# A change to a kernel

A Trainium2 kernel in Tile. Each change is traced through the code before it is run; then its result is given, and at the end why.

## The inputs

From the reference program:

~~~python
D_MODEL = 1024
BATCH = 1
SEQ = 256
DEPTH = 2
D_FF = 2816
FFN_RES = 0.5
EPS = 1e-6
SSM_HEADS = 16
SSM_HEAD_DIM = 64
SSM_D = SSM_HEADS * SSM_HEAD_DIM
SSM_GROUPS = 4
SSM_STATE = 128
SSM_CONV = 4
SSM_CHUNK = 128
SSM_XBC = SSM_D + 2 * SSM_GROUPS * SSM_STATE
MLA_HEADS = 8
MLA_Q_RANK = 384
MLA_KV_RANK = 256
MLA_NOPE = 64
MLA_ROPE = 32
MLA_QK = MLA_NOPE + MLA_ROPE
MLA_V = 64
ROPE_THETA = 10000.0
SWA_Q_HEADS = 8
SWA_KV_HEADS = 2
SWA_HD = 64
SWA_WINDOW = 128
GLA_HEADS = 4
GLA_DK = 64
GLA_DV = 128
GLA_RANK = 16
GLA_TAU = 16.0
GLA_CHUNK = 64
Q_BLOCK = 128
IN_EVEN = SSM_D + SSM_XBC + SSM_HEADS + MLA_Q_RANK + MLA_KV_RANK + MLA_ROPE
OUT_EVEN = SSM_D + MLA_HEADS * MLA_V
IN_ODD = (SWA_Q_HEADS * SWA_HD + 2 * SWA_KV_HEADS * SWA_HD
          + 2 * GLA_HEADS * GLA_DK + GLA_HEADS * GLA_DV + GLA_RANK + GLA_HEADS * GLA_DV)
OUT_ODD = SWA_Q_HEADS * SWA_HD + GLA_HEADS * GLA_DV
N_EVEN = (DEPTH + 1) // 2
N_ODD = DEPTH // 2
_first_inputs = setup_inputs
~~~

The reference program's inputs, by name, type and shape:

~~~text
x: float32 [1, 256, 1024]
positions: int32 [1, 256]
pre_norm: float32 [2, 1024]
pre_w_gate: float32 [2, 1024, 2816]
pre_w_up: float32 [2, 1024, 2816]
pre_w_down: float32 [2, 2816, 1024]
mix_norm: float32 [2, 1024]
post_norm: float32 [2, 1024]
post_w_gate: float32 [2, 1024, 2816]
post_w_up: float32 [2, 1024, 2816]
post_w_down: float32 [2, 2816, 1024]
e_w_in: float32 [1, 1024, 3760]
e_conv_w: float32 [1, 4, 2048]
e_conv_b: float32 [1, 2048]
e_dt_bias: float32 [1, 16]
e_a_log: float32 [1, 16]
e_d_skip: float32 [1, 16]
e_ssm_norm: float32 [1, 1024]
e_q_a_norm: float32 [1, 384]
e_w_q_b: float32 [1, 384, 768]
e_kv_a_norm: float32 [1, 256]
e_w_kv_b: float32 [1, 256, 1024]
e_q_norm: float32 [1, 96]
e_k_norm: float32 [1, 96]
e_w_out: float32 [1, 1536, 1024]
o_w_in: float32 [1, 1024, 2320]
o_q_norm: float32 [1, 64]
o_k_norm: float32 [1, 64]
o_sinks: float32 [1, 8]
o_w_gate_b: float32 [1, 16, 256]
o_gate_bias: float32 [1, 256]
o_gla_norm: float32 [1, 128]
o_w_out: float32 [1, 1024, 1024]
~~~

## The kernel

This version passes the check below. Parts that the changes do not touch are left out, as marked.

~~~python
import numpy as np
import concourse.bass as bass
import concourse.tile as tile
from concourse import mybir
dt = mybir.dt
F32 = dt.float32
F32R = dt.float32r
BF16 = dt.bfloat16
I32 = dt.int32
AF = mybir.ActivationFunctionType
ALU = mybir.AluOpType
X = mybir.AxisListType.X
P = 128
S = 256
D = 1024
KT = D // P
FF = 2816
NF = FF // P
G0 = 4
LAG = 6
TURN = 8
EPS = 1e-6
BIG = 1e30
TWO_PI = 2.0 * np.pi
# ... lines 25 to 30 stand in the diff
               ("k_rope", 32), ("inv", 16), ("swa_q", 64), ("swa_k", 64), ("sinks", 8), ("gla", 128)):
    ROW[_n] = slice(_c, _c + _w)
    _c += _w
ROW_N = _c
SQ = {n: slice(i * P, (i + 1) * P) for i, n in enumerate(("ident", "u", "u64"))}
def two_pi_parts():
    parts, rest = [], TWO_PI
    for _ in range(3):
        m, e = np.frexp(rest)
        p = float(np.ldexp(np.floor(m * 4096), e - 12))
        parts.append(p)
        rest -= p
    return parts + [rest]
class Stream:
    def __init__(self, nc, pool, flat, raw_bufs, bufs):
        self.nc, self.pool, self.flat = nc, pool, flat
        self.raw_bufs, self.bufs = raw_bufs, bufs
        self.off = 0
        self.n = 0
    def load(self, widths):
        nc = self.nc
        res = []
        for i, x in enumerate(widths):
            raw = self.pool.tile([P, x], F32, tag="raw", name=f"raw{self.n}_{i}", bufs=self.raw_bufs)
            nc.sync.dma_start(out=raw, in_=self.flat[self.off:self.off + P * x].rearrange("(p w) -> p w", w=x))
# ... lines 56 to 62 stand in the diff
        return res
class Net:
    def __init__(self, tc, edge, big, sb, wp, ps, args):
        self.tc, self.nc = tc, tc.nc
        self.edge, self.big, self.sb, self.ps, self.args = edge, big, sb, ps, args
        self.st = Stream(self.nc, wp, args["w"], 4, 8)
        self.k = 0
# ... lines 70 to 72 left out
    def blk(self, shape, name, dtype=F32, grp="b"):
        size = int(np.prod(shape[1:])) * 4
        tag, bufs = next((t, n) for t, m, n in self.POOLS[grp] if size <= m)
        return self.big.tile(shape, dtype, tag=tag, name=f"{name}_{self.uid()}", bufs=bufs)
    def small(self, shape, name, dtype=F32, bufs=1):
        return self.sb.tile(shape, dtype, tag="s_" + name, name=f"{name}_{self.uid()}", bufs=bufs)
    def bank(self, shape, name):
        return self.ps.tile(shape, F32, tag="ps", name=f"p_{name}_{self.uid()}", bufs=4)
    def sbank(self, shape, name, grp="b"):
        return self.ps.tile(shape, F32, tag="p" + grp, name=f"m_{name}_{self.uid()}", bufs=2)
    tbank = sbank
    def transpose(self, out, in_):
        k = in_.shape[0]
        return self.nc.tensor.transpose(out, in_, self.ident[:k, :k])
    def order(self, later, earlier):
        self.tc.add_manual_dep(later.ins, earlier.ins.name,
                               mybir.DependencyInfo(mybir.DependencyClass.NoSync, mybir.DependencyReason.DATA), reason="order")
    def in_turn(self, run):
        for a, b in zip(run, run[1:]):
            self.order(b, a)
    POOLS = {"a": (("a4", 4096, 9),), "b": (("b1", 1024, 2), ("b2", 2048, 4), ("b4", 4096, 13))}
    def constants(self):
        nc, a = self.nc, self.args
        self.sq = self.sb.tile([P, 3 * P], F32, tag="sq", name="sq", bufs=1)
        nc.gpsimd.dma_start(out=self.sq, in_=a["sq"])
# ... lines 98 to 103 stand in the diff
        nc.gpsimd.dma_start(out=self.row, in_=a["row"].partition_broadcast(P))
        self.conv = self.small([P, 16, 5], "conv")
        nc.gpsimd.dma_start(out=self.conv, in_=a["conv"])
        kq = self.small([96, 2], "kq")
        nc.gpsimd.dma_start(out=kq, in_=a["kq"])
        self.wg = self.small([17, 256], "wg")
        nc.gpsimd.dma_start(out=self.wg, in_=a["wg"])
# ... lines 111 to 119 left out
        nc.scalar.copy(out=self.identb, in_=self.ident)
# ... lines 121 to 123 left out
        after = out_[:, 0]
# ... lines 125 to 136 left out
    def rope_tables(self):
# ... lines 138 to 149 left out
        for _ in range(2):
# ... lines 151 to 165 left out
        for nm, row in (("q", "q_rope"), ("k", "k_rope")):
            g = self.row[:, ROW[row]]
            cg = self.small([P, 2, 2, 16], "cg" + nm)
            sg = self.small([P, 2, 2, 16], "sg" + nm)
# ... lines 170 to 180 left out
    def split(self, hi, lo, src):
        self.nc.scalar.copy(out=hi, in_=src)
        self.nc.vector.tensor_tensor(out=lo, in0=src, in1=hi.bitcast(F32), op=ALU.subtract)
    def power(self, out, in_):
        self.pow = self.nc.gpsimd.tensor_tensor(out=out, in0=in_, in1=self.mhalf[:, :in_.shape[1]], op=ALU.pow)
# ... lines 186 to 188 left out
    def hk(hT, k):
        return hT[k // 2][:, k % 2, 0, :], hT[k // 2][:, k % 2, 1, :]
    def norm(self, x, t, g, hT):
        nc = self.nc
        ss = self.small([P, 4], "ss", bufs=2)
        junk = self.small([P, 512], "junk")
        for h in range(2):
            nc.scalar.activation(out=junk, in_=x[:, h * 512:(h + 1) * 512], func=AF.Square, scale=1.0 / 32,
                                 accum_out=ss[:, h:h + 1])
# ... lines 198 to 201 left out
        for h in range(2):
# ... lines 203 to 205 left out
            for j in range(4):
                last = self.transpose(tp[:, j, :], h_[:, h * 512 + j * P:h * 512 + (j + 1) * P])
# ... lines 208 to 213 left out
    def mm_tok(self, out, at, ks, t, w, first, last):
        mm = self.nc.tensor.matmul
        c = slice(t * P, (t + 1) * P)
        for i, k in enumerate(ks):
# ... lines 218 to 220 left out
            mm(out, ah, wh, start=first and i == 0, stop=False)
            mm(out, al, wh, start=False, stop=False)
            mm(out, ah, wl, start=False, stop=last and i == len(ks) - 1)
    def in_tok(self, out, hT, t, w, n, per):
        for s, (hi, lo) in enumerate(w):
            ww = [(hi[:, j * n:(j + 1) * n], lo[:, j * n:(j + 1) * n]) for j in range(per)]
            self.mm_tok(out, lambda k: self.hk(hT, k), range(per * s, per * s + per), t, ww, s == 0, s == len(w) - 1)
    def in_ch(self, out, hT, w):
        mm = self.nc.tensor.matmul
        hi, lo = w
        for k in range(KT):
            cs = slice(k * P, (k + 1) * P)
            xh, xl = self.hk(hT, k)
# ... lines 234 to 246 stand in the diff
        acc = [[self.bank([P, 512], "acc") for _ in range(2)] for _ in range(2)]
        def step(k, w, t, halves=(0, 1)):
            ah, al = at(k, t)
            for h in halves:
                s = slice(h * 512, (h + 1) * 512)
                o = acc[t][h]
                first = nc.tensor.matmul(o, ah, w[0][:, s], start=k == 0, stop=False)
                nc.tensor.matmul(o, al, w[0][:, s], start=False, stop=False)
                nc.tensor.matmul(o, ah, w[1][:, s], start=False, stop=k == nk - 1)
                if t and turned and 2 * (k - nk + lag) + h >= turn:
                    self.order(first, turned.pop(0))
        def finish(t, h):
            s = slice(h * 512, (h + 1) * 512)
            nc.vector.scalar_tensor_tensor(out=x[t][:, s], in0=acc[t][h], scalar=scale, in1=x[t][:, s],
                                           op0=ALU.mult, op1=ALU.add)
            return after(t, h) or []
        turned = []
        held, k = [], 0
# ... lines 265 to 279 left out
    def ffn(self, hT, x, after):
        nc, st = self.nc, self.st
        act = [[self.blk([P, 4, S], f"act{s}{i}", F32R, grp="ab"[s == "l" and i > 1]) for i in range(6)] for s in "hl"]
        n0 = G0 * P
        wg = [s for _ in range(2) for s in st.load([2 * n0, 2 * n0])]
        wu = [s for _ in range(2) for s in st.load([2 * n0, 2 * n0])]
        for t in range(2):
            pg, pu = self.bank([P, n0], "g"), self.bank([P, n0], "u")
            self.in_tok(pg, hT, t, wg, n0, 2)
            self.in_tok(pu, hT, t, wu, n0, 2)
# ... lines 290 to 306 stand in the diff
            nc.scalar.activation(out=sg, in_=sg, func=AF.Silu)
            nc.vector.tensor_tensor(out=sg, in0=sg, in1=v[:, 1, :], op=ALU.mult)
            self.split(act[0][f // 4][:, f % 4, :], act[1][f // 4][:, f % 4, :], sg)
        def at(k, t):
# ... lines 311 to 324 stand in the diff
        o = self.sbank([P, 4, P], "att_o", "a")
        for j in range(4):
            for b in range(t + 1):
                for e in range(2):
# ... lines 329 to 346 stand in the diff
                nc.scalar.copy(out=pt[:, 4 * j:4 * j + 4, :], in_=tp)
        return pt
    def conv_silu(self, c, b, out):
        nc = self.nc
        cw = self.conv[:, c, :]
        v = self.small([P, S], "cv", bufs=3)
        nc.scalar.activation(out=v, in_=b, func=AF.Identity, scale=cw[:, 3:4], bias=cw[:, 4:5])
        for s in (1, 2, 3):
            nc.vector.scalar_tensor_tensor(out=v[:, s:], in0=b[:, :S - s], scalar=cw[:, 3 - s:4 - s], in1=v[:, s:],
                                           op0=ALU.mult, op1=ALU.add)
        th = self.small([P, S], "cth", bufs=2)
        self.tanh = nc.scalar.activation(out=th, in_=v, func=AF.Tanh)
        return nc.vector.scalar_tensor_tensor(out=out, in0=th, scalar=1.0, in1=v, op0=ALU.add, op1=ALU.mult)
    def apply_rope(self, out, x, t, which, nh):
        nc = self.nc
        cg, sg = self.rope[which]
        tmp = self.small([P, nh, 2, 16], f"rtmp{nh}")
        for h in range(2):
# ... lines 365 to 371 stand in the diff
        u = self.sq[:, SQ["u"]]
        w1 = [s for _ in range(2) for s in st.load([800, 800])]
        w2 = [s for _ in range(2) for s in st.load([576, 576])]
        dtv = self.small([P, 2, 16], "dtv")
        pe = self.small([P, 2, 32], "pe")
        ssn = self.small([P, 2, 4], "ssn")
# ... lines 378 to 380 left out
        for t in range(2):
            c = slice(t * P, (t + 1) * P)
            pq, pk = self.bank([P, 400], "qa"), self.bank([P, 288], "kva")
            self.in_tok(pq, hT, t, w1, 400, 2)
            self.in_tok(pk, hT, t, w2, 288, 2)
            nc.vector.tensor_tensor(out=dtv[:, t, :], in0=pq[:, :16], in1=row[:, ROW["dt_bias"]], op=ALU.add)
            junk = self.small([P, 512], "junk")
# ... lines 388 to 394 stand in the diff
            nc.vector.scalar_tensor_tensor(out=qn[:, :384], in0=pq[:, 16:], scalar=rsn[:, t, 0:1], in1=row[:, ROW["q_a"]], op0=ALU.mult, op1=ALU.mult)
            nc.vector.scalar_tensor_tensor(out=qn[:, 384:], in0=pk[:, :256], scalar=rsn[:, t, 1:2], in1=row[:, ROW["kv_a"]], op0=ALU.mult, op1=ALU.mult)
            tp = self.tbank([P, 3, P], "qaT", "a")
            for j in range(3):
                self.transpose(tp[:, j, :], qn[:, j * P:(j + 1) * P])
            self.split(qaT[0][:, :, c], qaT[1][:, :, c], tp)
            tp = self.tbank([P, 2, P], "kvT", "a")
            for j in range(2):
                self.transpose(tp[:, j, :], qn[:, (3 + j) * P:(4 + j) * P])
            self.split(kvT[:, 0, :, c], kvT[:, 1, :, c], tp)
        BC = [self.blk([P, 4, S], n) for n in ("BT", "CT")]
        def xbc(c, out):
            w = st.load([D])[0]
            b = self.bank([P, S], "xbc")
            self.in_ch(b, hT, w)
# ... lines 410 to 416 stand in the diff
        sq = self.small([P, 2, 8], "sqs")
        for t in range(2):
            qn = self.blk([P, 8, 96], "qnat", grp="a")
            qr = self.blk([P, 8, 2, 16], "qr")
            for j in range(2):
                b = self.bank([P, 4, 96], "qb")
                bf = b.rearrange("p a b -> p (a b)")
                for k in range(3):
                    self.mm_tok(bf, lambda k: (qaT[0][:, k, :], qaT[1][:, k, :]), [k], t,
                                [(wq[k][0][:, j * 384:(j + 1) * 384], wq[k][1][:, j * 384:(j + 1) * 384])], k == 0, k == 2)
                hs = slice(4 * j, 4 * j + 4)
                junk = self.small([P, 512], "junk")[:, :384].rearrange("p (a b) -> p a b", a=4)
                nc.scalar.activation(out=junk, in_=b, func=AF.Square)
# ... lines 430 to 438 stand in the diff
                    self.transpose(tp[:, i, :], qn[:, 4 * j + i, :])
                nc.scalar.copy(out=qT[t][:, 4 * j:4 * j + 4, :], in_=tp)
        xbc(12, BC[1][:, 0, :])
        wkv = st.load([D, D])
        for t in range(2):
            if t == 1:
                xbc(13, BC[1][:, 1, :])
            kn = self.blk([P, 8, 96], "knat", grp="a")
            pr = self.small([P, 1, 2, 16], "pr")
            self.apply_rope(pr, pe[:, t:t + 1, :].rearrange("p a (s d) -> p a s d", s=2), t, "k", 1)
            rk = self.small([P, 8], "rk", bufs=2)
            for j in range(2):
                b = self.bank([P, 4, P], "kvb")
# ... lines 452 to 455 left out
                hs = slice(4 * j, 4 * j + 4)
                junk = self.small([P, 512], "junk")[:, :256].rearrange("p (a b) -> p a b", a=4)
                nc.scalar.activation(out=junk, in_=b[:, :, :64], func=AF.Square)
                nc.vector.tensor_reduce(out=rk[:, hs], in_=junk, op=ALU.add, axis=X)
                nc.scalar.copy(out=V[:, t, hs, :], in_=b[:, :, 64:])
                nc.scalar.copy(out=kn[:, hs, :64], in_=b[:, :, :64])
            nc.vector.tensor_scalar(out=rk, in0=rk, scalar1=ssn[:, t, 2:3], scalar2=1.0 / 96, op0=ALU.add, op1=ALU.mult)
            nc.vector.tensor_scalar(out=rk, in0=rk, scalar1=EPS, scalar2=None, op0=ALU.add)
            self.power(rk, rk)
            nc.vector.tensor_tensor(out=kn[:, :, :64], in0=kn[:, :, :64], in1=rk.unsqueeze(2).broadcast_to([P, 8, 64]), op=ALU.mult)
            nc.gpsimd.tensor_tensor(out=kn[:, :, 64:], in0=pr.rearrange("p a s d -> p a (s d)").broadcast_to([P, 8, 32]),
                                    in1=rk.unsqueeze(2).broadcast_to([P, 8, 32]), op=ALU.mult)
            for j in range(2):
                tp = self.tbank([96, 4, P], "kT", "a")
                for i in range(4):
# ... lines 471 to 477 stand in the diff
        nc.scalar.activation(out=ea, in_=row[:, ROW["a_log"]], func=AF.Exp)
        a = self.small([P, 32], "a")
        nc.vector.scalar_tensor_tensor(out=a.rearrange("p (t h) -> p t h", t=2), in0=dts, scalar=-1.0,
                                       in1=ea.unsqueeze(1).broadcast_to([P, 2, 16]), op0=ALU.mult, op1=ALU.mult)
        ba = self.sbank([P, 32], "acs")
        mm(ba, u, a, start=True, stop=True)
# ... lines 484 to 488 left out
        nc.scalar.copy(out=at_, in_=bt)
# ... lines 490 to 492 left out
        nc.scalar.activation(out=eacs, in_=acs[:, 16:], func=AF.Exp)
        for i in (2, 3):
            xbc(12 + i, BC[1][:, i, :])
        den = self.small([P, 2, 8], "den")
        mx = self.small([P, 2, 8], "mx")
        PT = {}
        def softmax(t):
            n = 4 >> t
            kw = P * (t + 1)
            pr = [self.blk([P, 8 // (t + 1), kw], f"p{t}", grp="a") for _ in range(t + 1)]
            for j in range(8 // n):
                b = self.sbank([P, n, kw], "sc", "a")
                for i in range(n):
                    h = n * j + i
                    for kb in range(t + 1):
                        mm(b[:, i, kb * P:(kb + 1) * P], qT[t][:, h, :], kT[kb][:, h, :], start=i == 0 and kb == 0, stop=False,
                           skip_group_check=True)
                mm(b, self.identb, self.mask[:, 2 * P - kw:].unsqueeze(1).broadcast_to([P, n, kw]), start=False, stop=True, skip_group_check=True)
                hs = slice(n * j, n * j + n)
                nc.vector.tensor_reduce(out=mx[:, t, hs], in_=b, op=ALU.max, axis=X)
                nc.vector.scalar_tensor_tensor(out=mx[:, t, hs], in0=mx[:, t, hs], scalar=-1.0, in1=sq[:, t, hs], op0=ALU.mult, op1=ALU.mult)
# ... lines 514 to 529 stand in the diff
        def decays(t):
            c = slice(t * P, (t + 1) * P)
            b = self.sbank([P, 4, P], "CB")
            for g in range(4):
                mm(b[:, g, :], BC[0][:, g, c], BC[1][:, g, c], start=True, stop=True)
            cb = self.blk([P, 4, P], "cb")
            nc.vector.tensor_tensor(out=cb, in0=b, in1=u.unsqueeze(1).broadcast_to([P, 4, P]), op=ALU.mult)
            E = [self.blk([P, 8, P], f"E{t}{j}") for j in range(2)]
            for j in range(2):
                h = 16 * t + 8 * j
                nc.gpsimd.dma_start(out=E[j], in_=rows[h:h + 8, :].partition_broadcast(P))
            for g in range(4):
                eb = E[g // 2][:, 4 * (g % 2):4 * (g % 2) + 4, :]
# ... lines 543 to 550 stand in the diff
                nc.vector.tensor_tensor(out=eb, in0=eb, in1=cb[:, g:g + 1, :].broadcast_to([P, 4, P]), op=ALU.mult)
            return E
        E0 = decays(0)
        xs = [self.blk([P, D], f"xs{t}") for t in range(2)]
        xd = [self.blk([P, D], f"xd{t}") for t in range(2)]
        def hv(a):
            return a.rearrange("p (h d) -> p h d", d=64)
        for half in range(2):
            xT = self.blk([P, 4, S], "xT")
            for i in range(4):
                xbc(4 * half + i, xT[:, i, :])
            for t in range(2):
                tp = self.tbank([P, 4, P], "xsT")
                for i in range(4):
                    self.transpose(tp[:, i, :], xT[:, i, t * P:(t + 1) * P])
                cs = slice(512 * half, 512 * half + 512)
                hs = slice(8 * half, 8 * half + 8)
# ... lines 568 to 617 left out
        tp = self.tbank([P, 4, P], "Bn", "b")
        for g in range(4):
            self.transpose(tp[:, g, :], BC[0][:, g, :P])
        nc.scalar.copy(out=Bn, in_=tp)
# ... lines 622 to 643 left out
        self.proj(12, at, x, 1.0, after, lag=8, turn=9)
    def mixer1(self, hT, x, after):
        nc, st, row = self.nc, self.st, self.row
        mm = nc.tensor.matmul
# ... lines 648 to 658 left out
        qT = [qT_[:, t] for t in range(2)]
        sq = self.small([P, 2, 8], "ssq")
        rk = self.small([P, 2, 2], "srk")
        ga = self.small([P, 2, 16], "ga")
        for t in range(2):
            c = slice(t * P, (t + 1) * P)
            pk, pq = self.bank([P, 272], "kvg"), self.bank([P, 512], "q")
# ... lines 666 to 670 left out
            junk = self.small([P, 512], "junk")
# ... lines 672 to 677 left out
            for g in range(2):
                nc.vector.scalar_tensor_tensor(out=kn[:, g, :, :], in0=pk[:, 64 * g:64 * g + 64].unsqueeze(1).broadcast_to([P, 2, 64]),
                                               scalar=rk[:, t, g:g + 1], in1=gg.unsqueeze(1).broadcast_to([P, 2, 64]), op0=ALU.mult, op1=ALU.mult)
            tp = self.tbank([P, 2, P], "kT", "a")
            for g in range(2):
                self.transpose(tp[:, g, :], kn[:, g].rearrange("p a b -> p (a b)"))
            nc.scalar.copy(out=kT[:, :, c], in_=tp)
            self.in_tok(pq, hT, t, w2, 512, 2)
            qn = self.blk([P, 8, 64], "sqn", grp="a")
            junk = self.small([P, 512], "junk")
            nc.scalar.activation(out=junk, in_=pq, func=AF.Square)
            nc.vector.tensor_reduce(out=sq[:, t, :], in_=junk.rearrange("p (a b) -> p a b", a=8), op=ALU.add, axis=X)
            nc.vector.tensor_scalar(out=sq[:, t, :], in0=sq[:, t, :], scalar1=64 * EPS, scalar2=None, op0=ALU.add)
            self.power(sq[:, t, :], sq[:, t, :])
            nc.vector.tensor_tensor(out=qn, in0=pq.rearrange("p (a b) -> p a b", a=8), in1=sq[:, t, :].unsqueeze(2).broadcast_to([P, 8, 64]), op=ALU.mult)
# ... lines 693 to 699 stand in the diff
        PT = {}
        oT = [self.blk([P, 2, 4, P], f"oT{t}", F32R, grp="a") for t in range(2)]
        def scores(t):
            n = 4 >> t
            kw = P * (t + 1)
            m = 8 // (t + 1)
            pr = [self.blk([P, m, kw], f"p{t}", grp="a") for _ in range(t + 1)]
            dist = self.dist[:, 0, :] if t == 0 else self.dist[:, 1:, :].rearrange("p a b -> p (a b)")
            for jj in range(0, 8 // n, 2):
                bs = [self.sbank([P, n, kw], "sc", "a") for _ in range(2)]
                hs = lambda par, i: jj * n + 2 * i + par
                run = []
                for i in range(n):
                    for par, q in ((1, 0), (1, 1), (0, 0), (0, 1)):
                        p, c = slice(64 * par, 64 * par + 64), slice(64 * q, 64 * q + 64)
                        h = hs(par, i)
                        run.append(mm(bs[par][c, i, :], qT[t][p, h // 2, c], kT[p, h // 4, :kw], start=True, stop=True, skip_group_check=True))
                self.in_turn(run)
                for par in range(2):
                    for i in range(n):
                        h = hs(par, i)
                        o = pr[h // m][:, h % m, :]
                        nc.vector.scalar_tensor_tensor(out=o, in0=dist, scalar=-(2.0 ** -(h + 1)), in1=bs[par][:, i, :], op0=ALU.mult, op1=ALU.add)
            return pr
        def window(t, pr):
            m = 8 // (t + 1)
            for i in range(t + 1):
                nc.vector.tensor_reduce(out=mx[:, t, m * i:m * i + m], in_=pr[i], op=ALU.max, axis=X)
            nc.vector.tensor_tensor(out=mx[:, t, :], in0=mx[:, t, :], in1=row[:, ROW["sinks"]], op=ALU.max)
            nc.vector.tensor_tensor(out=es[:, t, :], in0=row[:, ROW["sinks"]], in1=mx[:, t, :], op=ALU.subtract)
            nc.scalar.activation(out=es[:, t, :], in_=es[:, t, :], func=AF.Exp)
            nc.vector.tensor_scalar(out=mx[:, t, :], in0=mx[:, t, :], scalar1=-1.0, scalar2=None, op0=ALU.mult)
            for h in range(8):
                o = pr[h // m][:, h % m, :]
                nc.scalar.activation(out=o, in_=o, func=AF.Exp, bias=mx[:, t, h:h + 1], accum_out=den[:, t, h:h + 1])
# ... lines 735 to 756 stand in the diff
            for c in range(2):
                self.in_ch(b[:, c, :], hT, w[c])
            return b
        def by_tok(put):
            w = [s for _ in range(2) for s in st.load([D, D])]
            for t in range(2):
                b = self.bank([P, 512], "tok")
                self.in_tok(b, hT, t, w, 512, 2)
                put(t, b)
        bk, bq = by_ch("gk"), by_ch("gq")
        gv_ = self.blk([P, 2, 512], "gv")
        gv = [gv_[:, t] for t in range(2)]
        by_tok(lambda t, b: nc.scalar.copy(out=gv[t], in_=b))
        n = [P, 2, 4, 64]
        b = self.sbank(n, "cum")
        for c in range(2):
# ... lines 773 to 787 stand in the diff
        qdec, ken = qk[:, :2], [qk[:, 2 + t] for t in range(2)]
        nc.vector.tensor_tensor(out=kend, in0=bk, in1=flat(left), op=ALU.mult)
        nc.vector.tensor_tensor(out=kinv, in0=bk, in1=ex[:, 1], op=ALU.mult)
        nc.vector.scalar_tensor_tensor(out=qdec, in0=bq, scalar=0.125, in1=ex[:, 0], op0=ALU.mult, op1=ALU.mult)
        tp = self.tbank([P, 2, 2, P], "ken")
        for t in range(2):
            for c in range(2):
                self.transpose(tp[:, t, c, :], kend[:, c, t * P:(t + 1) * P])
        nc.scalar.copy(out=qk[:, 2:].rearrange("p t (c k) -> p t c k", c=2), in_=tp)
        att = self.blk([P, 2, 4, P], "att")
        nc.gpsimd.memset(att, 0.0)
        bs = [self.sbank([P, 4, P], "att") for _ in range(2)]
        run = []
        for t in range(2):
            for i in range(2):
                for par, q in ((1, 0), (1, 1), (0, 0), (0, 1)):
                    p, o = slice(64 * par, 64 * par + 64), slice(64 * q, 64 * q + 64)
                    c = slice(t * P + 64 * q, t * P + 64 * q + 64)
                    run.append(mm(bs[par][o, 2 * t + i, o], kinv[p, i, c], qdec[p, i, c], start=True, stop=True, skip_group_check=True))
        self.in_turn(run)
        for par in range(2):
            for q in range(2):
                o = slice(64 * q, 64 * q + 64)
                nc.vector.copy_predicated(att.rearrange("p t (a b) l -> p (t a) b l", b=2)[o, :, par, o],
                                          u64[o, o].bitcast(I32).unsqueeze(1).broadcast_to([64, 4, 64]), bs[par][o, :, o])
        St_ = self.blk([P, 3, 2, P], "St")
        St = {ch + 1: St_[:, ch] for ch in range(3)}
        kvb = {}
        for chs in ((0, 2), (1,)):
            b = self.sbank([P, len(chs), 2, P], "kv")
            for i, ch in enumerate(chs):
                kvb[ch] = b[:, i]
# ... lines 820 to 826 stand in the diff
            else:
# ... lines 828 to 833 stand in the diff
            g = gate[t]
            nc.scalar.activation(out=g, in_=b, func=AF.Tanh, scale=0.5)
            nc.vector.scalar_tensor_tensor(out=g, in0=g, scalar=1.0, in1=b, op0=ALU.add, op1=ALU.mult)
            nc.vector.scalar_tensor_tensor(out=g.rearrange("p (h d) -> p h d", h=4), in0=g.rearrange("p (h d) -> p h d", h=4), scalar=0.5,
                                           in1=row[:, ROW["gla"]].unsqueeze(1).broadcast_to([P, 4, P]), op0=ALU.mult, op1=ALU.mult)
# ... lines 839 to 854 stand in the diff
                nc.scalar.activation(out=junk[:, :P], in_=b2[h % 2][:, h // 2, :], func=AF.Square, scale=P ** -0.5, accum_out=ss[:, h:h + 1])
            nc.vector.tensor_scalar(out=ss, in0=ss, scalar1=EPS, scalar2=None, op0=ALU.add)
            self.power(ss, ss)
            on = self.blk([P, 512], "gon")
            for h in range(4):
                s = slice(P * h, P * h + P)
                nc.vector.scalar_tensor_tensor(out=on[:, s], in0=b2[h % 2][:, h // 2, :], scalar=ss[:, h:h + 1], in1=gate[t][:, s], op0=ALU.mult, op1=ALU.mult)
            tp = self.tbank([P, 4, P], "gT", "a")
            for j in range(4):
                self.transpose(tp[:, j, :], on[:, j * P:(j + 1) * P])
            self.split(yT[t][:, 0], yT[t][:, 1], tp)
# ... lines 866 to 868 left out
        self.proj(8, at, x, 1.0, after, turn=8, lag=6)
    def run(self, out, steps):
# ... lines 871 to 873 left out
        g, hT = self.gain(steps[0][1], nc.scalar), self.new_hT()
# ... lines 875 to 881 left out
        for i, (what, _) in enumerate(steps):
            hT = self.step(what, hT, x, steps[i + 1][1] if i + 1 < len(steps) else None, out)
# ... lines 884 to 900 left out
def program(tc, args, out, steps=STEPS):
    with tc.tile_pool(name="edge", bufs=1) as edge, tc.tile_pool(name="big", bufs=1) as big, \
            tc.tile_pool(name="w", bufs=1) as wp, tc.tile_pool(name="sb", bufs=1) as sb, \
            tc.tile_pool(name="ps", bufs=1, space=bass.MemoryType.PSUM) as ps:
# ... lines 905 to 934 left out
def pack_mixer1(w_in, w_out):
    q, k, v, gq, gk, gv, ga, gr = np.split(w_in, np.cumsum([512, 128, 128, 256, 256, 512, 16]), axis=1)
# ... lines 937 to 946 left out
def layout(i, steps=STEPS):
# ... lines 948 to 965 left out
    before = (a[:, None] <= a[None, :]).astype(np.float32)
    same = (a[:, None] // 64 == a[None, :] // 64).astype(np.float32)
    sq = {"ident": np.eye(P, dtype=np.float32), "u": before, "u64": before * same}
    after = (a[None, :] > a[:, None]) * np.float32(BIG)
# ... lines 970 to 983 left out
~~~

## The check

Each version is built for the chip and then run in the instruction-level simulator with its race detector on. The run must end, and the outputs must be finite and agree with the reference within bounds. A version can fail by a data race, a semaphore race, a deadlock, NaN or inf, wrong values, a read of memory that it has not written, or a refusal by the build. The simulator fills memory that was never written with NaN and refuses most reads of bytes that still belong to an earlier tile. Tile gives a tile its slot at its first write; tiles of one tag take their slots in the order in which the code first writes them, while other ready work may be reordered; a deadlock over slots is found when the kernel is built. The race detector takes semaphore waits and drains, with what follows from them, as order. Queue order serves between TensorE's matmuls and transposes, except in the row-tile case below; on another engine it does not order a compute instruction's write after an earlier compute instruction's read, whatever the distance. It also counts as data races, when nothing orders them, two engines on one PSUM bank and 32-partition quadrant, reads included; two matmuls from different row tiles of one tiling mode into one bank and quadrant; and two Pool instructions in which different Q7 cores both read or both write the same 16 partitions, the cores being counted from each operand's start partition. A wait on an engine's compute instruction covers its earlier compute instructions. Most reads of SBUF or PSUM bytes last written under another tensor's name are refused, padding included.

## Change 1, to the kernel above

~~~diff
--- before.py
+++ after.py
@@ -25,6 +25,15 @@
 LOG1P = [1.0, -0.4999990165233612, 0.3332996368408203, -0.24954134225845337, 0.1967593878507614,
          -0.15305590629577637, 0.10603651404380798, -0.056959498673677444, 0.01985144428908825,
          -0.0032440212089568377]
+def by_roots(c):
+    r = np.roots(c[::-1])
+    root, = (float(x.real) for x in r if x.imag == 0)
+    pairs = [(1.0, -float(x.real), float(x.imag) ** 2) for x in r if x.imag > 0]
+    m = np.sqrt(abs(c[-1]))
+    pairs[0] = tuple(float(f * y) for f, y in zip((m, m, m * m), pairs[0]))
+    assert c[-1] < 0 and len(pairs) == 4
+    return root, pairs
+ROOT, PAIRS = by_roots(LOG1P)
 ROW = {}
 _c = 0
 for _n, _w in (("dt_bias", 16), ("a_log", 16), ("d_skip", 16), ("q_a", 384), ("kv_a", 256), ("q_rope", 32),
@@ -56,7 +65,9 @@
             self.off += P * x
             hi = self.pool.tile([P, x], F32R, tag="wh", name=f"wh{self.n}_{i}", bufs=self.bufs)
             lo = self.pool.tile([P, x], F32R, tag="wl", name=f"wl{self.n}_{i}", bufs=self.bufs)
-            nc.scalar.copy(out=hi, in_=raw)
+            self.cast = nc.scalar.copy(out=hi, in_=raw)
+            if i == 0:
+                self.first = self.cast
             nc.vector.tensor_tensor(out=lo, in0=raw, in1=hi.bitcast(F32), op=ALU.subtract)
             res.append((hi, lo))
         self.n += 1
@@ -98,6 +109,9 @@
         self.ident = self.sq[:, SQ["ident"]]
         self.mhalf = self.small([P, 8], "mhalf")
         nc.gpsimd.memset(self.mhalf, -0.5)
+        self.roots = self.small([P, 4], "roots")
+        for i, (_, shift, _) in enumerate(PAIRS):
+            nc.gpsimd.memset(self.roots[:, i:i + 1], shift)
     def constants_more(self):
         nc, a = self.nc, self.args
         self.row = self.sb.tile([P, ROW_N], F32, tag="row", name="row", bufs=1)
@@ -234,13 +248,16 @@
             mm(out, hi[:, cs], xh, start=k == 0, stop=False)
             mm(out, hi[:, cs], xl, start=False, stop=False)
             mm(out, lo[:, cs], xh, start=False, stop=k == KT - 1)
-    def in_ch2(self, out, hT, w):
+    def in_ch2(self, out, hT, w, within=None):
         mm = self.nc.tensor.matmul
         hi, lo = w
         for k in range(KT):
             cs = slice(k * P, (k + 1) * P)
-            mm(out, hi[:, cs], hT[k // 2][:, k % 2], start=k == 0, stop=k == KT - 1, skip_group_check=True)
-            mm(out[:, 0, :], lo[:, cs], self.hk(hT, k)[0], start=False, stop=k == KT - 1, skip_group_check=True)
+            first = mm(out, hi[:, cs], hT[k // 2][:, k % 2], start=k == 0, stop=k == KT - 1, skip_group_check=True)
+            run = [first] + within() if k == 0 and within else []
+            second = mm(out[:, 0, :], lo[:, cs], self.hk(hT, k)[0], start=False, stop=k == KT - 1, skip_group_check=True)
+            if run:
+                self.in_turn(run + [second])
     def proj(self, nk, at, x, scale, after, turn=TURN, lag=LAG):
         nc, st = self.nc, self.st
         after(None, 0)
@@ -290,17 +307,20 @@
             sg = self.blk([P, n0], "sg")
             nc.scalar.activation(out=sg, in_=pg, func=AF.Silu)
             nc.vector.tensor_tensor(out=sg, in0=sg, in1=pu, op=ALU.mult)
-            tp = self.tbank([P, G0, P], "ffT", "a")
-            for j in range(G0):
-                self.transpose(tp[:, j, :], sg[:, j * P:(j + 1) * P])
-            c = (slice(None), slice(0, G0), slice(t * P, (t + 1) * P))
-            self.split(act[0][0][c], act[1][0][c], tp)
+            def turn(t=t, sg=sg):
+                tp = self.tbank([P, G0, P], "ffT", "a")
+                run = [self.transpose(tp[:, j, :], sg[:, j * P:(j + 1) * P]) for j in range(G0)]
+                c = (slice(None), slice(0, G0), slice(t * P, (t + 1) * P))
+                self.split(act[0][0][c], act[1][0][c], tp)
+                return run
+            if t == 0:
+                turn()
         for f in range(G0, NF):
             w = st.load([D, D])
             v = self.blk([P, 2, S], "sg")
             for j in range(2):
                 b = self.bank([P, 2, S], "gu"[j])
-                self.in_ch2(b, hT, w[j])
+                self.in_ch2(b, hT, w[j], turn if (f, j) == (G0 + 1, 0) else None)
                 nc.scalar.copy(out=v[:, j, :], in_=b[:, 1, :])
                 nc.vector.tensor_tensor(out=v[:, j, :], in0=v[:, j, :], in1=b[:, 0, :], op=ALU.add)
             sg = v[:, 0, :]
@@ -311,14 +331,27 @@
             c = slice(t * P, (t + 1) * P)
             return act[0][k // 4][:, k % 4, c], act[1][k // 4][:, k % 4, c]
         self.proj(NF, at, x, 0.5, after)
-    def log1p_exp(self, v, e, name):
+    def log1p_exp(self, v, e, name, behind=None):
         nc = self.nc
-        nc.scalar.activation(out=e, in_=v, func=AF.Abs)
+        first = nc.scalar.activation(out=e, in_=v, func=AF.Abs)
+        if behind is not None:
+            self.order(first, behind)
         nc.scalar.activation(out=e, in_=e, func=AF.Exp, scale=-1.0)
         acc = self.blk(list(v.shape), name)
         nc.vector.tensor_scalar(out=acc, in0=e, scalar1=LOG1P[-1], scalar2=None, op0=ALU.mult)
         for c in LOG1P[-2::-1]:
             nc.vector.scalar_tensor_tensor(out=acc, in0=acc, scalar=c, in1=e, op0=ALU.add, op1=ALU.mult)
+        return acc
+    def neg_log1p_exp(self, v, e, name):
+        nc = self.nc
+        nc.scalar.activation(out=e, in_=v, func=AF.Abs)
+        nc.scalar.activation(out=e, in_=e, func=AF.Exp, scale=-1.0)
+        acc, *sq = [self.blk(list(v.shape), name) for _ in range(3)]
+        nc.vector.scalar_tensor_tensor(out=acc, in0=e, scalar=-ROOT, in1=e, op0=ALU.add, op1=ALU.mult)
+        for i, (scale, _, add) in enumerate(PAIRS):
+            q = sq[i % 2]
+            nc.scalar.activation(out=q, in_=e, func=AF.Square, scale=scale, bias=self.roots[:, i:i + 1])
+            nc.vector.scalar_tensor_tensor(out=acc, in0=q, scalar=add, in1=acc, op0=ALU.add, op1=ALU.mult)
         return acc
     def attend(self, t, pt, v, out):
         nc = self.nc
@@ -329,18 +362,20 @@
                     h = 2 * j + e
                     nc.tensor.matmul(o[64 * e:64 * e + 64, j, :], v(b, h), pt(b, h), start=b == 0, stop=b == t, skip_group_check=True)
         self.split(out[0], out[1], o)
-    def normalize(self, p, den):
+    def normalize(self, p, den, eng=None):
         n, k = p.shape[1:]
         rden = self.small([P, n], f"rden{n}", bufs=2)
         self.nc.vector.reciprocal(out=rden, in_=den)
-        self.nc.gpsimd.tensor_tensor(out=p, in0=p, in1=rden.unsqueeze(2).broadcast_to([P, n, k]), op=ALU.mult)
-    def turn_probs(self, p, n, name):
+        (eng or self.nc.gpsimd).tensor_tensor(out=p, in0=p, in1=rden.unsqueeze(2).broadcast_to([P, n, k]), op=ALU.mult)
+    def turn_probs(self, p, n, name, behind=None):
         nc = self.nc
         pt = self.blk([P, 8, P], name, grp="a")
         for j in range(2):
             tp = self.tbank([P, 4, P], "pT", "a")
             for i in range(4):
-                self.transpose(tp[:, i, :], p(4 * j + i))
+                first = self.transpose(tp[:, i, :], p(4 * j + i))
+                if i == 0 and behind is not None:
+                    self.order(first, behind)
             if (n + j) % 2:
                 nc.vector.tensor_copy(out=pt[:, 4 * j:4 * j + 4, :], in_=tp)
             else:
@@ -365,7 +400,7 @@
             shape = [P, nh, 16]
             nc.gpsimd.tensor_tensor(out=out[:, :, h, :], in0=x[:, :, h, :], in1=cg[:, t, h:h + 1, :].broadcast_to(shape), op=ALU.mult)
             nc.gpsimd.tensor_tensor(out=tmp[:, :, h, :], in0=x[:, :, 1 - h, :], in1=sg[:, t, h:h + 1, :].broadcast_to(shape), op=ALU.mult)
-        nc.gpsimd.tensor_tensor(out=out, in0=out, in1=tmp, op=ALU.add)
+        return nc.gpsimd.tensor_tensor(out=out, in0=out, in1=tmp, op=ALU.add)
     def mixer0(self, hT, x, after):
         nc, st, row = self.nc, self.st, self.row
         mm = nc.tensor.matmul
@@ -388,7 +423,7 @@
             nc.scalar.activation(out=junk[:, :384], in_=pq[:, 16:], func=AF.Square, scale=384.0 ** -0.5, accum_out=ssn[:, t, 0:1])
             nc.scalar.activation(out=junk[:, :256], in_=pk[:, :256], func=AF.Square, scale=1.0 / 16, accum_out=ssn[:, t, 1:2])
             nc.scalar.copy(out=pe[:, t, :], in_=pk[:, 256:])
-            nc.scalar.activation(out=junk[:, :32], in_=pk[:, 256:], func=AF.Square, accum_out=ssn[:, t, 2:3])
+            squares = nc.scalar.activation(out=junk[:, :32], in_=pk[:, 256:], func=AF.Square, accum_out=ssn[:, t, 2:3])
             nc.vector.tensor_scalar(out=ssn[:, t, 0:2], in0=ssn[:, t, 0:2], scalar1=EPS, scalar2=None, op0=ALU.add)
             self.power(rsn[:, t, :], ssn[:, t, 0:2])
             qn = self.blk([P, 640], "qn", grp="a")
@@ -410,7 +445,9 @@
             return self.conv_silu(c, b, out)
         for i in range(4):
             xbc(8 + i, BC[0][:, i, :])
-        wq = st.load([768, 768]) + st.load([768])
+        wq = st.load([768, 768])
+        self.order(st.first, squares)
+        wq += st.load([768])
         V = self.blk([P, 2, 8, 64], "V", grp="a")
         qT = [self.blk([96, 8, P], f"qT{t}", grp="a") for t in range(2)]
         kT = [self.blk([96, 8, P], f"kT{t}", grp="a") for t in range(2)]
@@ -430,9 +467,10 @@
                 nc.vector.tensor_reduce(out=sq[:, t, hs], in_=junk, op=ALU.add, axis=X)
                 nc.scalar.copy(out=qn[:, hs, :64], in_=b[:, :, :64])
                 nc.scalar.copy(out=qr[:, hs, :, :], in_=b[:, :, 64:].rearrange("p a (s d) -> p a s d", s=2))
-            self.apply_rope(qn[:, :, 64:].rearrange("p a (s d) -> p a s d", s=2), qr, t, "q", 8)
+            roped = self.apply_rope(qn[:, :, 64:].rearrange("p a (s d) -> p a s d", s=2), qr, t, "q", 8)
             nc.vector.tensor_scalar(out=sq[:, t, :], in0=sq[:, t, :], scalar1=96 * EPS, scalar2=None, op0=ALU.add)
             self.power(sq[:, t, :], sq[:, t, :])
+            self.order(self.pow, roped)
             for j in range(2):
                 tp = self.tbank([96, 4, P], "qT", "a")
                 for i in range(4):
@@ -471,7 +509,7 @@
                     self.transpose(tp[:, i, :], kn[:, 4 * j + i, :])
                 nc.scalar.activation(out=kT[t][:, 4 * j:4 * j + 4, :], in_=tp, func=AF.Copy, scale=self.kgain)
         e = self.small([P, 2, 16], "dte")
-        l1 = self.log1p_exp(dtv, e, "dtl")
+        l1 = self.log1p_exp(dtv, e, "dtl", squares)
         dts = self.edge.tile([P, 2, 16], F32, tag="dts", name="dts", bufs=1)
         nc.vector.scalar_tensor_tensor(out=dts, in0=dtv, scalar=0.0, in1=l1, op0=ALU.max, op1=ALU.add)
         ea = self.small([P, 16], "ea")
@@ -514,16 +552,18 @@
                 for i in range(n):
                     h = n * j + i
                     m = 8 // (t + 1)
-                    nc.scalar.activation(out=pr[h // m][:, h % m, :], in_=b[:, i, :], func=AF.Exp, scale=sq[:, t, h:h + 1],
-                                         bias=mx[:, t, h:h + 1], accum_out=den[:, t, h:h + 1])
+                    self.exp = nc.scalar.activation(out=pr[h // m][:, h % m, :], in_=b[:, i, :], func=AF.Exp, scale=sq[:, t, h:h + 1],
+                                                    bias=mx[:, t, h:h + 1], accum_out=den[:, t, h:h + 1])
                 m = 8 // (t + 1)
                 h = n * j
                 self.normalize(pr[h // m][:, h % m:h % m + n, :], den[:, t, hs])
             for kb in range(t + 1):
                 PT[t, kb] = self.turn_probs(lambda h: pr[h // m][:, h % m, kb * P:(kb + 1) * P], kb, f"pT{t}{kb}")
         oT = [self.blk([P, 2, 4, P], f"oT{t}", F32R, grp="a") for t in range(2)]
+        exps = []
         for t in range(2):
             softmax(t)
+            exps.append(self.exp)
             self.attend(t, lambda b, h: PT[t, b][:, h, :], lambda b, h: V[:, b, h, :],
                         (oT[t][:, 0], oT[t][:, 1]))
         dec = self.small([P, 16], "dec")
@@ -543,8 +583,8 @@
                 for i in range(4):
                     h = t * 16 + 4 * g + i
                     first = nc.scalar.activation(out=eb[:, i, :], in_=eb[:, i, :], func=AF.Relu, scale=-1.0, bias=acs[:, h:h + 1])
-                    if t == g == i == 0:
-                        self.order(first, self.tanh)
+                    if g == i == 0:
+                        self.order(first, exps[t])
                 nc.scalar.activation(out=eb, in_=eb, func=AF.Exp, scale=-1.0)
                 if t == 0:
                     nc.gpsimd.tensor_copy(out=dec[:, 4 * g:4 * g + 4].unsqueeze(2), in_=eb[:, :, P - 1:P])
@@ -693,7 +733,7 @@
             tp = self.tbank([P, 4, P], "qT", "a")
             for j in range(4):
                 self.transpose(tp[:, j, :], qn[:, 2 * j:2 * j + 2, :].rearrange("p a b -> p (a b)"))
-            nc.vector.tensor_copy(out=qT[t], in_=tp)
+            nc.scalar.copy(out=qT[t], in_=tp)
         den = self.small([P, 2, 8], "den")
         mx = self.small([P, 2, 8], "mx")
         es = self.small([P, 2, 8], "es")
@@ -735,22 +775,24 @@
             nc.vector.tensor_tensor(out=den[:, t, :], in0=den[:, t, :], in1=es[:, t, :], op=ALU.add)
             for j in range(2 * t + 2):
                 h, n = 4 * j // (t + 1), 4 // (t + 1)
-                self.normalize(pr[h // m][:, h % m:h % m + n, :], den[:, t, h:h + n])
+                self.normalize(pr[h // m][:, h % m:h % m + n, :], den[:, t, h:h + n], nc.vector)
+        def attention(t, pr, behind=None):
+            m = 8 // (t + 1)
             for kb in range(t + 1):
-                PT[t, kb] = self.turn_probs(lambda h: pr[h // m][:, h % m, kb * P:(kb + 1) * P], kb, f"pT{t}{kb}")
-        pr = [scores(t) for t in range(2)]
-        for t in range(2):
-            window(t, pr[t])
+                PT[t, kb] = self.turn_probs(lambda h: pr[h // m][:, h % m, kb * P:(kb + 1) * P], kb, f"pT{t}{kb}", behind)
             self.attend(t, lambda b, h: PT[t, b][:, h, :], lambda b, h: V[:, b, h // 4, :],
                         (oT[t][:, 0], oT[t][:, 1]))
+        pr = [scores(t) for t in range(2)]
+        for t in range(2):
+            window(t, pr[t])
+        attention(0, pr[0])
         b = self.sbank([P, 2, 256], "g")
         for t in range(2):
             mm(b[:, t, :], gaT[:, t * P:(t + 1) * P], self.wg, start=True, stop=True)
         v, e, g_ = [self.blk([P, 2, 256], n) for n in ("gv", "ge", "gg")]
         nc.scalar.copy(out=v, in_=b)
-        l1 = self.log1p_exp(v, e, "gl")
-        nc.vector.scalar_tensor_tensor(out=g_, in0=v, scalar=0.0, in1=l1, op0=ALU.min, op1=ALU.subtract)
-        nc.vector.tensor_scalar(out=g_, in0=g_, scalar1=1.0 / 16, scalar2=None, op0=ALU.mult)
+        l1 = self.neg_log1p_exp(v, e, "gl")
+        nc.vector.scalar_tensor_tensor(out=g_, in0=v, scalar=0.0, in1=l1, op0=ALU.min, op1=ALU.add)
         def by_ch(name):
             w = st.load([D, D])
             b = self.bank([P, 2, S], name)
@@ -773,15 +815,15 @@
             for t in range(2):
                 mm(b[:, c, 2 * t:2 * t + 2, :].rearrange("p a b -> p (a b)"), g_[:, t, c * P:(c + 1) * P], u64, start=True, stop=True)
         cum, left = self.blk(n, "cum"), self.blk(n, "left")
-        nc.vector.tensor_copy(out=cum, in_=b)
+        nc.scalar.copy(out=cum, in_=b)
         nc.vector.tensor_tensor(out=left, in0=cum[:, :, :, 63:64].broadcast_to(n), in1=cum, op=ALU.subtract)
         ex = self.blk([P, 2, 2, S], "gex")
         bl = self.small([P, 2, 4], "bl")
         flat = lambda v: v.rearrange("p c a b -> p c (a b)")
-        nc.scalar.activation(out=left, in_=left, func=AF.Exp)
-        nc.scalar.activation(out=ex[:, 1], in_=flat(cum), func=AF.Exp, scale=-1.0)
-        nc.scalar.activation(out=ex[:, 0], in_=flat(cum), func=AF.Exp)
-        nc.scalar.activation(out=bl, in_=cum[:, :, :, 63], func=AF.Exp)
+        nc.scalar.activation(out=left, in_=left, func=AF.Exp, scale=1.0 / 16)
+        nc.scalar.activation(out=ex[:, 1], in_=flat(cum), func=AF.Exp, scale=-1.0 / 16)
+        nc.scalar.activation(out=ex[:, 0], in_=flat(cum), func=AF.Exp, scale=1.0 / 16)
+        nc.scalar.activation(out=bl, in_=cum[:, :, :, 63], func=AF.Exp, scale=1.0 / 16)
         kk = self.blk([P, 4, S], "gkk")
         kend, kinv = kk[:, :2], kk[:, 2:]
         qk = self.blk([P, 4, S], "gqk")
@@ -820,7 +862,7 @@
                 t, r = ch // 2, slice(64 * (ch % 2), 64 * (ch % 2) + 64)
                 for h in range(4):
                     p = slice(64 * (h % 2), 64 * (h % 2) + 64)
-                    mm(kvb[ch][p, h // 2, :], ken[t][r, 64 * h:64 * h + 64], gv[t][r, P * h:P * h + P], start=True, stop=True)
+                    last = mm(kvb[ch][p, h // 2, :], ken[t][r, 64 * h:64 * h + 64], gv[t][r, P * h:P * h + P], start=True, stop=True)
         for ch in range(3):
             if ch == 0:
                 nc.scalar.copy(out=St[1], in_=kvb[0])
@@ -828,6 +870,7 @@
                 for c in range(2):
                     nc.vector.scalar_tensor_tensor(out=St[ch + 1][:, c, :], in0=St[ch][:, c, :], scalar=bl[:, c, ch:ch + 1],
                                                    in1=kvb[ch][:, c, :], op0=ALU.mult, op1=ALU.add)
+        attention(1, pr[1], last)
         gate_ = self.blk([P, 2, 512], "ggate")
         gate = [gate_[:, t] for t in range(2)]
         def put_gate(t, b):
@@ -839,16 +882,23 @@
         by_tok(put_gate)
         yT = [self.blk([P, 2, 4, P], f"gT{t}", F32R, grp="a") for t in range(2)]
         bo = [self.sbank([P, 2, 2, P], "o") for _ in range(2)]
+        half = [slice(0, 64), slice(64, 128)]
+        run = []
+        for t in range(2):
+            for h in range(4):
+                run.append(mm(bo[h % 2][:, t, h // 2, :], att[:, t, h, :], gv[t][:, P * h:P * h + P],
+                              start=t == 0 and h < 2, stop=False, skip_group_check=True))
+        for t in range(2):
+            for i in range(2):
+                for par, q in ((1, 0), (1, 1), (0, 0), (0, 1)):
+                    ch = 2 * t + q
+                    if ch:
+                        p = half[par]
+                        run.append(mm(bo[par][half[q], t, i, :], qdec[p, i, 64 * ch:64 * ch + 64], St[ch][p, i, :], start=False,
+                                      stop=True, skip_group_check=True))
+        self.in_turn(run)
         for t in range(2):
             b2 = [b[:, t] for b in bo]
-            for h in range(4):
-                b = b2[h % 2]
-                p = slice(64 * (h % 2), 64 * (h % 2) + 64)
-                chs = [ch for ch in (2 * t, 2 * t + 1) if ch]
-                mm(b[:, h // 2, :], att[:, t, h, :], gv[t][:, P * h:P * h + P], start=True, stop=False, skip_group_check=True)
-                for ch in chs:
-                    o = slice(64 * (ch % 2), 64 * (ch % 2) + 64)
-                    mm(b[o, h // 2, :], qdec[p, h // 2, 64 * ch:64 * ch + 64], St[ch][p, h // 2, :], start=False, stop=ch == chs[-1], skip_group_check=True)
             ss = self.small([P, 4], "ssg", bufs=2)
             junk = self.small([P, 512], "junk")
             for h in range(4):
~~~

### Trace

1. Hunks in diff order.
 - `by_roots`: `ROOT`, four `PAIRS`.
 - `Stream.load`: keeps handles `self.cast`, `self.first`.
 - `constants`: new tile `roots` [P, 4], four Pool memsets.
 - `in_ch2`: optional `within` between two matmuls at k = 0.
 - `ffn`: transposes of t = 1 moved into `turn`; tags `b2` (sg) and `pa` (ffT).
 - `log1p_exp`: `behind`. New `neg_log1p_exp`: three `blk` tiles.
 - `normalize`, `turn_probs`: engine choice, `behind`.
 - `apply_rope`, `mixer0`: returned handles, NoSync orders on `squares`, `roped`, `exps`.
 - `mixer1`: PSUM copies moved to ScalarE, `attention` split from `window`, `neg_log1p_exp` used, 1/16 moved into the exp scales, the `o` matmuls regrouped in banks `bo`.

2. `by_roots`. `LOG1P` has 10 coefficients, so degree 9; the real root is unpacked by `root,` and four pairs are asserted. With r the real part and s the imaginary part, each pair stands for (e - r)² + s². The first pair is scaled by m = sqrt|c9|: `scale` m, shift -m·r, add m²·s², which gives |c9| times the quadratic. Since c9 = -0.0032 is negative, e(e - ROOT) times the product is minus the old polynomial. `g_` accordingly changes from `op1=ALU.subtract` to `ALU.add`. The algebra closes.

3. `roots`. Column i is written by `nc.gpsimd.memset(self.roots[:, i:i + 1], shift)` for i = 0 to 3, and read as `bias=self.roots[:, i:i + 1]`, a [P, 1] operand. All four columns are written under that name before the read. ACTIVATE computes func(scale·in + bias), so Square gives the wanted term. Closed.

4. `in_ch2` with `turn`. Does the transpose group at f = 5, j = 0 wait on a slot that it blocks? `sg` for t = 0 and t = 1 has 512·4 = 2048 bytes, tag `b2` with 4 slots. `v` of f = 4 and of f = 5 take two more at most before the t = 1 transposes release `sg`. `v` of f = 5 is written after `in_ch2`, and the f = 6 tile can take the slot of t = 0. The defaults `t=t, sg=sg` bind t = 1, whatever `sg` means later. The transposes go to a `pa` bank, not the open bank `b`. `at` reads `act` only in `proj`, later. Closed.

5. Orders in `mixer0`. `self.order(st.first, squares)` joins two ScalarE instructions, the earlier traced earlier; `st.first` is still the cast of the first load of wq, because the second load follows. `self.order(self.pow, roped)` joins two Pool instructions in code order. `exps` is filled before `E0 = decays(0)`, so `exps[t]` exists. All edges point back in the code, so none alone makes a cycle.

6. `neg_log1p_exp` slots. In `mixer1`: `v, e, g_ = [self.blk([P, 2, 256], n) ...]`. `blk` computes 2·256·4 = 2048 bytes; in `POOLS["b"]` the entry `("b1", 1024, 2)` is too small and `("b2", 2048, 4)` matches. So the tag is `b2`, with 4 slots. `list(v.shape)` gives the same 2048 bytes for `acc` and both `sq`, so they are `b2` too.

7. How many are live? First writes in code order:
 - `nc.scalar.copy(out=v, in_=b)`: `v`, one slot.
 - `activation(out=e, in_=v, func=AF.Abs)`: `e`, two.
 - `scalar_tensor_tensor(out=acc, in0=e, scalar=-ROOT, ...)`: `acc`, three.
 - i = 0: `q = sq[0]`, the Square writes it: four. Then `acc` is updated from it.
 - i = 1: `q = sq[1]`, first write: a fifth slot is needed.

8. Can one of the four be released before i = 1?
 - `v` is read by `scalar_tensor_tensor(out=g_, in0=v, ...)` after the function returns.
 - `e` is the input of the Squares at i = 1, 2 and 3.
 - `acc` is read and rewritten at i = 1, 2, 3 and read as `l1`.
 - `sq[0]` is written again at i = 2, since `sq[i % 2]` picks it.

 A tile's release depends on all its accessors. The i = 1 Square waits for a release; every candidate release waits for an instruction that comes after that Square through `acc` (the i = 1 update reads `sq[1]`, and i = 2 and `g_` need that `acc`). For `e`, the i = 1 Square is itself an accessor. For `sq[0]`, the i = 2 update chains on `acc` from i = 1. This is a cycle.

9. Could reordering evade it? The i = 2 Square could be issued early only if `sq[0]`'s i = 0 reader is done, but its i = 2 reader still needs `acc` from i = 1. No order frees a slot. Does another tag serve these tiles? `blk` defaults to `grp="b"`, and neither the call nor `POOLS` is altered. Does the count fit the passing code? Before, `v`, `e`, `acc`, `g_` make exactly four, which 4 slots hold. Now `v`, `e`, `acc`, `sq[0]`, `sq[1]`, `g_` make six, with five needed at once.

10. `attention(1)` moved. `pr[1]` (two `a4` tiles) now lives until after `kv`; its first writes precede, and `pT10`, `pT11`, then `gT0`, `gT1`, follow in code order. The full `a4` count needs left-out lines (648 to 658), so it is not settled. `last` is the final `kv` matmul, before `attention(1, pr[1], last)`; the edge points back.

11. The `o` matmuls. Each `bo` tile is [P, 2, 2, P], 2048 bytes, one bank. `start=t == 0 and h < 2` starts once per bank (h = 0 on `bo[0]`, h = 1 on `bo[1]`) over all four quadrants. The Trainium skill's PSUM page says that such a start clears the bits of the whole bank for the quadrants written, so the later column groups overwrite first and then accumulate. Rows `half[par]` always go to `bo[par]`, so two row tiles of one tiling mode never share a bank here. Chunk 0 is skipped by `if ch`. The readers come after the whole run. Closed.

12. ScalarE copies and scales. `nc.scalar.copy(out=qT[t], in_=tp)` and `copy(out=cum, in_=b)` read PSUM, which ScalarE may do. All four exps of `cum` and `left` carry 1/16, signs kept. `normalize` on `nc.vector` uses SBUF operands. Closed.

13. Weighing. Steps 7 to 9 give five simultaneously live `b2` tiles on four slots, on every schedule and independent of hidden lines. Slot deadlocks are found when the kernel is built, before any value or race can be seen. The open `a4` count would give at most the same class. The forecast is a deadlock at the first write of `sq[1]` in `neg_log1p_exp`.

Verdict before the run: it deadlocks (chance of passing: 3 in 100).

### Result

The version deadlocked.

~~~text
DeadlockException: Deadlock detected!
Tile gl_605_7446 (needed by I-7450, InstActivation from kernel.py::353) is waiting for a slot of tag 'b2' of pool 'big' (bufs=4); all of that tag's slots are held by ge_601_7439, gl_603_7444, gl_604_7445, gv_600_7438.
Tile p_acc_648_7918 (needed by I-7934, InstMatmult from kernel.py::270) is waiting for a slot of tag 'ps' of pool 'ps' (bufs=4); all of that tag's slots are held by p_gk_606_7469, p_gq_607_7530, p_tok_633_7796, p_tok_634_7824.
Tile wh146_0_8138 (needed by I-8140, InstTensorCopy from kernel.py::68) is waiting for a slot of tag 'wh' of pool 'w' (bufs=8); all of that tag's slots are held by wh142_0_7924, wh142_1_7930, wh143_0_7960, wh143_1_7966, wh144_0_7984, wh144_1_7990, wh145_0_8008, wh145_1_8014.
Tile raw148_0_8160 (needed by I-8161, InstDMACopy from kernel.py::64) is waiting for a slot of tag 'raw' of pool 'w' (bufs=4); all of that tag's slots are held by raw146_0_8136, raw146_1_8142, raw147_0_8148, raw147_1_8154.
If the tiles on a line above must be live at the same time, raise bufs= for their tag or give some of them another tag.
  line 1030, in kernel: with tile.TileContext(nc, schedule_with_timeline_sim=True) as tc:
~~~

## Trying a fix

Steps 6 to 9 found this fault. Tag 'b2' (bufs=4) is held by gv_600, ge_601, gl_603 and gl_604: `v`, `e`, `acc`, `sq[0]`. I-7450, the Square at i = 1, needs gl_605, `sq[1]`. One 4096-byte `b4` tile for both squares keeps their alternation and leaves 'b2' four tiles.

~~~diff
--- before.py
+++ after.py
@@ -347,8 +347,9 @@
         nc.scalar.activation(out=e, in_=v, func=AF.Abs)
         nc.scalar.activation(out=e, in_=e, func=AF.Exp, scale=-1.0)
-        acc, *sq = [self.blk(list(v.shape), name) for _ in range(3)]
+        acc = self.blk(list(v.shape), name)
+        sq = self.blk([P, 2] + list(v.shape[1:]), name + "q")
         nc.vector.scalar_tensor_tensor(out=acc, in0=e, scalar=-ROOT, in1=e, op0=ALU.add, op1=ALU.mult)
         for i, (scale, _, add) in enumerate(PAIRS):
-            q = sq[i % 2]
+            q = sq[:, i % 2]
             nc.scalar.activation(out=q, in_=e, func=AF.Square, scale=scale, bias=self.roots[:, i:i + 1])
             nc.vector.scalar_tensor_tensor(out=acc, in0=q, scalar=add, in1=acc, op0=ALU.add, op1=ALU.mult)
~~~

`v`, `e`, `acc` and `g_` are again the only `b2` tiles here, as in the passing version. The pair is 2·2·256·4 = 4096 bytes, which `blk` puts in `b4` with 13 slots, before `gv`, `gex`, `gkk` and `gqk` claim theirs; no space is added. Left-out lines could hold more `b4` tiles, but that is unlikely to fill 13. The larger risk is a fault that the deadlock hid, such as the `a4` count around `attention(1)` or the regrouped `o` matmuls. Chance of passing: 82 in 100.

The patched version passed the check.

The pass confirms that five tiles on four `b2` slots were the fault and that one `b4` slot was free for the pair. The patch cures it and adds no order. The two squares still alternate but now give up their slot together. That left-out lines would not fill `b4` was a guess, which the run bears out. The patched version was not run on a chip. No other printed place shows this slip.

## Why change 1 failed

The check states half of the rule that decides the case: a tile gets its slot at its first write. The other half is that a slot is free again only after the last use of the tile that holds it. Before the change `v`, `e`, `acc` and `g_` were four tiles for the four slots of `b2`, and the polynomial was built up in `acc` alone, with no square to hold beside it.

On a chip. The build stops while the instructions are being ordered, so no program exists and nothing reaches a chip.

The trace in hindsight. The forecast was right, and steps 6 to 9 decided it.

Step 4 holds: the two `sg` tiles with `v` of f = 4 and of f = 5 make four, the slot of t = 0 is free again after its own transposes, and the t = 1 transposes come before `v` of f = 5 is written.

Step 10 left the `a4` count open because of left-out lines. The patched version keeps that code and passes, which settles it.

To carry over. When a change adds tiles, find the tag of each, from its bytes where the size chooses the tag, and count the tiles still needed at each first write, the caller's own included, against that tag's slots.
